# A change to a kernel

A Trainium2 kernel in raw Bass. Each change is traced through the code before it is run; then its result is given, and at the end why.

## The inputs

From the reference program:

~~~python
D_MODEL = 1024
BATCH = 1
SEQ = 256
DEPTH = 2
N_MEM = 256
DN_HEADS = 4
DN_HEAD_DIM = 128
DN_WIDTH = DN_HEADS * DN_HEAD_DIM
DN_CONV = 4
DN_CHUNK = 64
DA_HEADS = 8
DA_HEAD_DIM = 64
DA_WIDTH = DA_HEADS * DA_HEAD_DIM
DA_BRANCHES = ((128, 1), (512, 4), (2048, 16))
DA_BLOCK = 128
MIX_WIDTH = DN_WIDTH + DA_WIDTH
AB_IN = 4 * DN_WIDTH + 2 * DN_HEADS + 3 * DA_WIDTH
SC_WIDTH = D_MODEL
SC_CONV = 3
XA_HEADS = 4
XA_HEAD_DIM = D_MODEL // XA_HEADS
N_EXPERTS = 16
N_GROUPS = 4
EXPERTS_PER_GROUP = N_EXPERTS // N_GROUPS
TOP_K = 2
D_EXPERT = D_MODEL // 2
DEEPNORM_ALPHA = (2 * DEPTH) ** 0.25
DEEPNORM_BETA = (8 * DEPTH) ** -0.25
LN_EPS = 1e-5
RMS_EPS = 1e-6
N_EVEN = (DEPTH + 1) // 2
N_ODD = DEPTH // 2
kernel_name = 'hybrid_deltanet_dilated_shortconv_moe'
_drawn_inputs = setup_inputs
def setup_inputs(seed: int = 0) -> dict:
    key = jax.random.key(seed)
    ks = jax.random.split(key, 24)
    f32 = jnp.float32
    def nrm(k, shape, scale):
        return scale * jax.random.normal(k, shape, f32)
    d = D_MODEL
    dt = jnp.exp(jax.random.uniform(ks[5], (N_EVEN, DN_HEADS), f32, math.log(1e-3), math.log(1e-1)))
    return {
        'x': nrm(ks[0], (BATCH, SEQ, d), 1.0),
        'mem': nrm(ks[1], (BATCH, N_MEM, d), 1.0),
        'ab_w_in': nrm(ks[2], (N_EVEN, d, AB_IN), d ** -0.5),
        'ab_conv_w': nrm(ks[3], (N_EVEN, DN_CONV, 3 * DN_WIDTH), DN_CONV ** -0.5),
        'ab_a_log': jnp.log(jax.random.uniform(ks[4], (N_EVEN, DN_HEADS), f32, 1.0, 16.0)),
        'ab_dt_bias': dt + jnp.log(-jnp.expm1(-dt)),
        'ab_norm_w': 1.0 + nrm(ks[6], (N_EVEN, DN_HEAD_DIM), 0.02),
        'ab_w_out': nrm(ks[7], (N_EVEN, MIX_WIDTH, d), DEEPNORM_BETA * MIX_WIDTH ** -0.5),
        'sc_w_in': nrm(ks[8], (N_ODD, d, 3 * SC_WIDTH), d ** -0.5),
        'sc_conv_w': nrm(ks[9], (N_ODD, SC_CONV, SC_WIDTH), SC_CONV ** -0.5),
        'sc_w_out': nrm(ks[10], (N_ODD, SC_WIDTH, d), DEEPNORM_BETA * SC_WIDTH ** -0.5),
        'xa_w_q': nrm(ks[11], (DEPTH, d, d), d ** -0.5),
        'xa_w_kv': nrm(ks[12], (DEPTH, d, 2 * d), d ** -0.5),
        'xa_w_o': nrm(ks[13], (DEPTH, d, d), DEEPNORM_BETA * d ** -0.5),
        'router_w': nrm(ks[14], (d, N_EXPERTS), d ** -0.5),
        'router_b': nrm(ks[15], (N_EXPERTS,), 0.01),
        'moe_w_gate': nrm(ks[16], (DEPTH, N_EXPERTS, d, D_EXPERT), d ** -0.5),
        'moe_w_up': nrm(ks[17], (DEPTH, N_EXPERTS, d, D_EXPERT), d ** -0.5),
        'moe_w_down': nrm(ks[18], (DEPTH, N_EXPERTS, D_EXPERT, d), DEEPNORM_BETA * D_EXPERT ** -0.5),
        'ln_g': 1.0 + nrm(ks[19], (DEPTH, 3, d), 0.02),
        'ln_b': nrm(ks[20], (DEPTH, 3, d), 0.02),
    }
def setup_inputs(seed=0):
    import zlib
    import numpy as np
    out = dict(_drawn_inputs(seed))
    spreads = {}
    factors = {'ab_norm_w': 2.936}
    for name, (base, spread) in spreads.items():
        noise = np.random.default_rng([zlib.crc32(name.encode()), seed]).standard_normal(out[name].shape)
        drawn = base * np.exp(spread * noise) if base else spread * noise
        out[name] = __import__('jax').numpy.asarray(drawn.astype(out[name].dtype))
    for name, factor in factors.items():
        out[name] = (out[name] * factor).astype(out[name].dtype)
    return out
~~~

## The kernel

This version passes the check below. Parts that the changes do not touch are left out, as marked.

~~~python
from contextlib import ExitStack
import numpy as np
import concourse.bass as bass
from concourse import mybir
F32 = mybir.dt.float32
BF16 = mybir.dt.bfloat16
I32 = mybir.dt.int32
ALU = mybir.AluOpType
ACTF = mybir.ActivationFunctionType
AX = mybir.AxisListType.X
P = 128
PE, ACT, DVE, POOL = "pe", "act", "dve", "pool"
BANKS = 8
BANK = 512
NEG = -1.0e30
def trunk_steps():
    def transposed(kind, *who):
        return [(kind, *who, t, g) for t in range(2) for g in range(2)]
    def normed(l, s):
        out = []
        for t in range(2):
            out += [("ln_stats", l, s, t), ("ln_rstd", l, s, t), ("ln_norm", l, s, t)]
        for t in range(2):
            out += [("hT", l, s, t, g) for g in range(2)]
        return out + [("ln_h", l, s, t) for t in range(2)]
    def cross_kv(l):
        return ([("xk", l, m) for m in range(4)] + [("xv", l, half, t) for half in range(2) for t in range(2)])
    def cross(l):
        return [("xq", l, 0), ("xq", l, 1), ("xs", l, 0), ("xq", l, 2), ("xn", l, 0), ("xs", l, 1), ("xp", l, 0),
                ("xq", l, 3), ("xo", l, 0), ("xn", l, 1), ("xs", l, 2), ("xp", l, 1), ("xs", l, 3), ("xo", l, 1),
                ("xn", l, 2), ("xp", l, 2), ("y_first", l, 1, 0, 0), ("xn", l, 3), ("xo", l, 2), ("xp", l, 3),
                ("y_first", l, 1, 1, 0), ("xo", l, 3)]
    def projected(l, s):
        return [("y", l, s, half, t) for half in range(2) for t in range(2)]
    def projected_normed(l, s, *between):
        def ln(t):
            return [("ln_stats", l, s, t), ("ln_rstd", l, s, t), ("ln_norm", l, s, t)]
        def hT(t):
            return [("hT", l, s, t, g) for g in range(2)]
        return ([("y", l, s, 0, 0), ("y", l, s, 1, 0)] + ln(0) + [("y", l, s, 0, 1)] + hT(0) + [("y", l, s, 1, 1)] + ln(1)
                + list(between) + hT(1) + [("ln_h", l, s, t) for t in range(2)])
# ... lines 42 to 80 left out
TAKES = {
# ... lines 82 to 92 left out
EMPTIES = {"qkv": DVE, "rowg": DVE, "rowh": DVE, "xs": ACT}
def takes(step):
    if step[0] in ("xT", "memT", "hT"):
        return (PE, ACT) if step[-1] == 0 else (PE, DVE)
    return TAKES[step[0]]
def empties(step):
    return EMPTIES.get(step[0]) or takes(step)[-1]
def trunk_kernel(nc, x, mem, ab_w_in, ab_conv_w, ab_a_log, ab_dt_bias, ab_norm_w, ab_w_out, sc_w_in, sc_conv_w,
                 sc_w_out, xa_w_q, xa_w_kv, xa_w_o, router_w, router_b, moe_w_gate, moe_w_up, moe_w_down,
                 ln_g, ln_b, out):
    _, T, D = x.shape
    NT = T // P
    KD = D // P
    DEPTH, E, _, F = moe_w_gate.shape
    NH = ab_a_log.shape[1]
    DH = ab_norm_w.shape[1]
    W = NH * DH
    NA = 8
    AH = W // NA
    XH = 4
    G = 4
    PAIRS = E // 2
    SLOTS = 64
    ALPHA = float((2 * DEPTH) ** 0.25)
    LN_EPS, RMS_EPS = 1e-5, 1e-6
    TAPS, STAPS = ab_conv_w.shape[1], sc_conv_w.shape[1]
# ... lines 119 to 124 left out
        assert s not in count, s
# ... lines 126 to 129 left out
    bank_of, before = {}, {}
# ... lines 131 to 142 left out
    def cols(w, c0):
        return w[:, c0:c0 + BANK].rearrange("(k p) n -> p k n", p=P)
    XW = [xa_w_q[l] for l in range(DEPTH)]
    q0, z0, ba0, d0 = 0, 3 * W, 4 * W, 4 * W + 2 * NH
    slot_reader = {}
    stream = []
    def slot(src, *readers):
        for r in readers:
            slot_reader.setdefault(r, []).append(len(stream))
        stream.append((src, readers[-1]))
    def experts_slots(l):
        for _ in range(3 * E):
            stream.append(None)
# ... lines 156 to 163 left out
    def out_slots(w, l, s):
        for half in range(2):
            slot(cols(w, half * BANK), ("y", l, s, half, 0), ("y", l, s, half, 1))
    def k_slot(l, m):
        slot(cols(xa_w_kv[l], m * BANK), ("xk", l, 2 * m), ("xk", l, 2 * m + 1))
    def v_slot(l, half):
        slot(cols(xa_w_kv[l], D + half * BANK), ("xv", l, half, 0), ("xv", l, half, 1))
    def q_slots(l):
        for m in range(2):
            slot(cols(xa_w_q[l], m * BANK), ("xq", l, 2 * m), ("xq", l, 2 * m + 1))
# ... lines 174 to 181 left out
    first_expert_slot = [len(stream)]
# ... lines 183 to 185 left out
        for kind, part in (("sc_c", 1), ("sc_h", 2), ("sc_b", 0)):
# ... lines 187 to 194 left out
    RING = 6
    with ExitStack() as ctx:
        def sb(name, shape, dt=F32):
            return ctx.enter_context(nc.sbuf_tensor(name, shape, dt))
        def sem(name):
            return ctx.enter_context(nc.semaphore(name))
        ps = ctx.enter_context(nc.psum_tensor("ps", [P, BANKS, BANK], F32))
        ring = sb("ring", [P, RING, KD * BANK])
        h = sb("h", [P, NT, D])
        hn = sb("hn", [P, NT, D])
        hT = sb("hT", [P, KD, T])
# ... lines 206 to 220 left out
        ARENA = 15900
        arena = sb("arena", [P, ARENA])
        taken = [0]
        def carve(*shape, at=None):
            n = int(np.prod(shape))
            o = taken[0] if at is None else at
            taken[0] = max(taken[0], o + n)
            assert taken[0] <= ARENA, taken[0]
            v = arena[:, o:o + n]
            if len(shape) == 2:
                v = v.rearrange("p (a b) -> p a b", a=shape[0])
            if len(shape) == 3:
                v = v.rearrange("p (a b c) -> p a b c", a=shape[0], b=shape[1])
            return v
        qkv = carve(12, T)
        at_x = taken[0]
        X = carve(NT, NH, P)
        U = carve(NT, NH, P)
# ... lines 239 to 246 left out
        DU = carve(NT, NH, P)
        DL = carve(NT, NH, P)
# ... lines 249 to 268 left out
        kdz = gain.rearrange("p a b -> p (a b)").rearrange("p (a b) -> p a b", a=NA)
        catT = hn.rearrange("p a b -> p (a b)").rearrange("p (a b) -> p a b", a=KD)
        memtok = carve(NT, D, at=at_b)
        levels = sb("levels", [P, 7, P], BF16)
# ... lines 273 to 275 left out
        shutL = dpT[1][:, 0:P]
        di = carve(384, at=at_x).bitcast(I32)
        dj = carve(384, at=at_x + 384).bitcast(I32)
        df = carve(384, at=at_x + 768)
        dg = carve(384, at=at_x + 1152)
        taken_ab = taken[0]
        taken[0] = 0
        xkT = carve(KD, T)
        xv = carve(NT, D)
        lnb = carve(NT, 2, 6)
        lnm = carve(NT, 4)
        at_sc = taken[0]
        xqT = carve(KD, T)
        xoT = carve(KD, T)
        xpr = [carve(NT, T) for _ in range(2)]
        xpT = [carve(NT, T) for _ in range(2)]
        xmx = [carve(NT) for _ in range(2)]
        xden = [carve(NT) for _ in range(2)]
        xrec = [carve(NT) for _ in range(2)]
        sc_y = carve(KD, T, at=at_sc)
        sc_u = carve(4, T, at=at_sc + KD * T)
        sc_a = carve(4, T, at=at_sc + (KD + 4) * T)
        taken[0] = at_sc
        onehot = carve(NT, 2, SLOTS)
        gated = carve(NT, 2, SLOTS)
        gatedT = carve(T)
        xg = carve(D)
        xgT = carve(KD, P)
        silu = carve(F)
        hid = carve(F)
        hidT = carve(4, P)
        outp = carve(D)
        lg = carve(NT, E)
        sc = carve(NT, E)
        sel = carve(NT, E)
        gates = carve(NT, E)
        ta, tb, tc, oh1, posm = (carve(NT, E) for _ in range(5))
        hi, lo = carve(NT * G, 2), carve(NT * G, 2)
        g1, g2, g3, g4 = (carve(NT, G) for _ in range(4))
        s1, s2 = carve(NT), carve(NT)
        maxc = carve(4)
        lgT = carve(T)
        gidx = sb("gidx", [P, NT, G])
        eidx = sb("eidx", [P, NT, E])
        rounds = sb("rounds", [P, 1], I32)
        nexp = sb("nexp", [P, 1])
        steps_sem = {PE: sem("pe_steps"), ACT: sem("act_steps"), DVE: sem("dve_steps"), POOL: sem("pool_steps")}
        dve_own, act_own, pool_own = sem("dve_own"), sem("act_own"), sem("pool_own")
        slot_full = [sem(f"slot_full{i}") for i in range(RING)]
        x_in = [sem(f"x_in{t}") for t in range(NT)]
        mem_in, rows_in, wba_in, vec_in, gain_in = (
            sem(n) for n in ("mem_in", "rows_in", "wba_in", "vec_in", "gain_in"))
        decay_in = sem("decay_in")
        stored = sem("stored")
        rounds_known = sem("rounds_known")
        ex_pe, ex_act, ex_dve = sem("ex_pe"), sem("ex_act"), sem("ex_dve")
        of = [{n: sem(f"of{l}_{n}") for n in ("slots", "pe", "act", "dve", "shift", "end")} for l in range(DEPTH)]
        def at(engine, step):
            return steps_sem[engine], count[step][engine]
        PE_PAIR, ACT_PAIR, DVE_PAIR = 14, 6, 10
        PE_ALL, ACT_ALL, DVE_ALL = PAIRS * PE_PAIR, PAIRS * ACT_PAIR, PAIRS * DVE_PAIR + 1
        def first(p):
            return isinstance(p, int) and p == 0
        def last(p):
            return isinstance(p, int) and p == PAIRS - 1
        def n_pe(l, kind, p):
            if kind in ("X0", "X1", "XT0", "XT1") and first(p):
                return l * PE_ALL + 1 + ("X0", "X1", "XT0", "XT1").index(kind)
            if kind in ("G", "U"):
                return l * PE_ALL + PE_PAIR * p + (4 if first(p) else 0) + (1 if kind == "G" else 2)
            if kind[0] == "Y":
                if last(p):
                    return l * PE_ALL + PE_ALL - 4 + 1 + int(kind[1])
                return l * PE_ALL + PE_PAIR * (p + 1) + 3 + int(kind[1])
            if kind[0] == "X":
                return l * PE_ALL + PE_PAIR * (p - 1) + {"X0": 7, "X1": 8, "XT0": 11, "XT1": 12}[kind]
            return (l * PE_ALL + PE_PAIR * p + {"HT": 9, "PT": 10, "O0": 13, "O1": 14}[kind]
                    - ({"HT": 2, "PT": 2, "O0": 4, "O1": 4}[kind] if last(p) else 0))
        def n_act(l, kind, p):
            if kind in ("X0", "XT0") and first(p):
                return l * ACT_ALL + 1 + ("X0", "XT0").index(kind)
            if kind in ("X0", "XT0"):
                return l * ACT_ALL + ACT_PAIR * (p - 1) + {"X0": 4, "XT0": 6}[kind]
            return (l * ACT_ALL + ACT_PAIR * p + {"silu": 3, "HT": 5, "O0": 7, "O1": 8}[kind]
                    - ({"silu": 0, "HT": 1, "O0": 2, "O1": 2}[kind] if last(p) else 0))
        def n_dve(l, kind, p):
            if first(p) and kind in ("onehot", "X1", "XT1", "scaled"):
                return l * DVE_ALL + 1 + ("onehot", "X1", "XT1", "scaled").index(kind)
            if kind in ("onehot", "X1", "XT1"):
                return l * DVE_ALL + DVE_PAIR * (p - 1) + {"onehot": 2, "X1": 8, "XT1": 10}[kind] + (
                    4 if kind == "onehot" and isinstance(p, int) and p == 1 else 0)
            if kind[0] == "Y":
                if last(p):
                    return l * DVE_ALL + DVE_ALL - 4 + 1 + int(kind[1])
                return (l * DVE_ALL + DVE_PAIR * (p + 1) + 4 + int(kind[1])
                        - (1 if isinstance(p, int) and p == PAIRS - 2 else 0))
            return (l * DVE_ALL + DVE_PAIR * p + {"gated": 1, "hid": 3, "PT": 9}[kind]
                    + (4 if first(p) and kind != "PT" else 0)
                    - ({"gated": 0, "hid": 1, "PT": 2}[kind] if last(p) else 0))
        BK = {"G": 0, "U": 1, "X0": 2, "X1": 3, "XT0": 2, "XT1": 3, "HT": 4, "PT": 5, "O0": 6, "O1": 7,
              "Y0": 4, "Y1": 5, "Y2": 6, "Y3": 7}
        def ring_at(l, part, j):
            return (first_expert_slot[l] + 2 * part + j) % RING
        def uses_before(l, part, j):
            return (first_expert_slot[l] + 2 * part + j) // RING
        def wide(v):
            return v.rearrange("p (k n) -> p k n", k=KD)
        def tall(v):
            return v.rearrange("p (k n) -> p k n", k=4)
        block = ctx.enter_context(nc.Block())
        @block.sync
        def _(sp):
            def expert_src(l, part, e):
                w = (moe_w_gate, moe_w_up, moe_w_down)[part]
                return w[l, e].rearrange("(k p) n -> p k n", p=P)
            def expert_dst(l, part, j):
                s = ring[:, ring_at(l, part, j), :]
                return tall(s) if part == 2 else wide(s)
            def load_pair(l, p, free):
                for part in range(3):
                    if free:
                        sp.wait_ge(ex_pe, n_pe(l, ("G", "U", "O1")[part], p - 1))
                    for j in range(2):
                        if not free:
                            sp.wait_ge(*at(PE, stream[first_expert_slot[l] + 2 * part + j - RING][1]))
                        sp.dma_start(expert_dst(l, part, j), expert_src(l, part, 2 * p + j)).then_inc(
                            slot_full[ring_at(l, part, j)], 16)
            def overflow(l):
                sp.wait_ge(rounds_known, l + 1)
                nr = sp.value_load(rounds[0:1, 0:1], min_val=1, max_val=4)
                with sp.If(nr > 1):
                    sp.wait_ge(ex_pe, (l + 1) * PE_ALL)
                    with sp.Fori(1, nr) as b:
                        with sp.Fori(0, PAIRS) as p:
                            i = (b - 1) * PAIRS + p
                            sp.wait_ge(of[l]["dve"], i * 9 + 1)
                            for part in range(3):
                                for j in range(2):
                                    sp.dma_start(expert_dst(l, part, j), expert_src(l, part, 2 * p + j)).then_inc(
                                        of[l]["slots"], 16)
                    sp.wait_ge(of[l]["end"], 1)
            for t in range(NT):
                sp.dma_start(h[:, t, :], x[0].rearrange("(t p) d -> p t d", p=P)[:, t, :]).then_inc(x_in[t], 16)
            sp.dma_start(wba[:], ab_w_in[0][:, ba0:ba0 + 2 * NH].rearrange("(k p) n -> p k n", p=P)).then_inc(wba_in, 16)
            l = -1
            i = 0
            while i < len(stream):
                if i == 4:
                    sp.dma_start(memtok, mem[0].rearrange("(t p) d -> p t d", p=P)).then_inc(mem_in, 16)
                if stream[i] is None:
                    l += 1
                    load_pair(l, 0, False)
                    load_pair(l, 1, True)
                    with sp.Fori(2, PAIRS) as p:
                        load_pair(l, p, True)
                    overflow(l)
                    i += 3 * E
                    continue
                if i >= RING:
                    if stream[i - RING] is None:
                        j = i - RING - first_expert_slot[l]
                        part = (j % 6) // 2
                        sp.wait_ge(ex_pe, n_pe(l, ("G", "U", "O1")[part], PAIRS - 1))
                    else:
                        sp.wait_ge(*at(PE, stream[i - RING][1]))
                sp.dma_start(wide(ring[:, i % RING, :]), stream[i][0]).then_inc(slot_full[i % RING], 16)
                i += 1
            for t in range(NT):
                sp.wait_ge(*(at(DVE, ("last_h",)) if t else at(POOL, ("ln_h", 1, 2, 0))))
                sp.dma_start(out[0].rearrange("(t p) d -> p t d", p=P)[:, t, :], h[:, t, :]).then_inc(stored, 16)
            sp.wait_ge(stored, 16 * NT)
        @block.gpsimd
        def _(pool):
            own = [0]
            def link(ins):
                own[0] += 1
                ins.then_inc(pool_own, 1)
                pool.wait_ge(pool_own, own[0])
            def done(ins):
                ins.then_inc(steps_sem[POOL], 1)
            for step in steps:
                if POOL not in takes(step):
                    continue
                kind = step[0]
# ... lines 460 to 518 left out
        def _(act):
            own = [0]
            def link(ins):
                own[0] += 1
                ins.then_inc(act_own, 1)
                act.wait_ge(act_own, own[0])
            def done(ins):
                ins.then_inc(steps_sem[ACT], 1)
            def gains(l, s):
                for i, w in enumerate((ln_g, ln_b)):
                    act.dma_start(gain[:, i, :], w[l, s:s + 1, :].to_broadcast([P, D])).then_inc(gain_in, 16)
# ... lines 530 to 537 left out
            def experts(l):
                def gather_out(p):
                    act.wait_ge(ex_pe, n_pe(l, "X0", p))
                    nc.scalar.activation(xg[:, 0:BANK], ps[:, BK["X0"], :], ACTF.Copy).then_inc(ex_act, 1)
                def gatherT_out(p):
                    act.wait_ge(ex_pe, n_pe(l, "XT0", p))
                    for k in range(4):
                        ins = nc.scalar.activation(xgT[:, k, :], ps[:, BK["XT0"], k * P:(k + 1) * P], ACTF.Identity,
                                                   bias=bias_col(l, 1, k), scale=gain_col(l, 1, k))
                    ins.then_inc(ex_act, 1)
                def pair(p):
                    act.wait_ge(ex_pe, n_pe(l, "G", p))
                    if not first(p):
                        act.wait_ge(ex_dve, n_dve(l, "hid", p - 1))
                    nc.scalar.activation(silu, ps[:, BK["G"], :], ACTF.Silu).then_inc(ex_act, 1)
                    if not last(p):
                        gather_out(p + 1)
                    act.wait_ge(ex_pe, n_pe(l, "HT", p))
                    nc.scalar.activation(hidT, ps[:, BK["HT"], :].rearrange("p (a b) -> p a b", a=4),
                                         ACTF.Copy).then_inc(ex_act, 1)
                    if not last(p):
                        gatherT_out(p + 1)
                    for half in range(2):
                        act.wait_ge(ex_pe, n_pe(l, f"O{half}", p))
                        nc.scalar.activation(outp[:, half * BANK:(half + 1) * BANK], ps[:, BK[f"O{half}"], :],
                                             ACTF.Copy).then_inc(ex_act, 1)
                gather_out(0)
                gatherT_out(0)
                pair(0)
                with act.Fori(1, PAIRS - 1) as p:
                    pair(p)
                pair(PAIRS - 1)
                act.wait_ge(rounds_known, l + 1)
                nr = act.value_load(rounds[0:1, 0:1], min_val=1, max_val=4)
                with act.If(nr > 1):
                    with act.Fori(1, nr) as b:
                        with act.Fori(0, PAIRS) as p:
                            act.wait_ge(of[l]["pe"], ((b - 1) * PAIRS + p) * 7 + 4)
                            nc.scalar.activation(silu, ps[:, BK["G"], :], ACTF.Silu).then_inc(of[l]["act"], 1)
            def gain_col(l, s, k):
                c = (3 * l + s) * KD + k
                return par[:, 1, c:c + 1]
            def bias_col(l, s, k):
                c = 48 + (3 * l + s) * KD + k
                return par[:, 1, c:c + 1]
            def psum(step):
                return ps[:, bank_of[step], :]
            for n, seg in enumerate(segments):
                if n:
                    experts(n - 1)
                for step in seg:
# ... lines 589 to 738 left out
                    elif kind == "sc_c":
# ... lines 740 to 742 left out
                        if (half, m) == (0, 0):
                            for t in range(NT):
                                act.wait_ge(*at(DVE, ("hT", 0, 2, t, 1)))
                        done(nc.scalar.activation(sc_u[:, 2 * m:2 * m + 2, :], psum(step).rearrange("p (a b) -> p a b", a=2),
                                                  ACTF.Copy))
# ... lines 748 to 754 left out
        def _(dve):
            own = [0]
            V = nc.vector
            def link(ins):
                own[0] += 1
                ins.then_inc(dve_own, 1)
                dve.wait_ge(dve_own, own[0])
            def done(ins):
                ins.then_inc(steps_sem[DVE], 1)
            def gain_col(l, s, k):
                c = (3 * l + s) * KD + k
                return par[:, 1, c:c + 1]
            def bias_col(l, s, k):
                c = 48 + (3 * l + s) * KD + k
                return par[:, 1, c:c + 1]
            def psum(step):
                return ps[:, bank_of[step], :]
            def over_slots(v):
                return v.unsqueeze(3).to_broadcast([P, NT, 2, SLOTS])
            def slots_over():
                return slot_no[:].unsqueeze(1).unsqueeze(1).to_broadcast([P, NT, 2, SLOTS])
            def build_onehot(p):
                return V.tensor_tensor(onehot, slots_over(), over_slots(posm[:, :, bass.ds(2 * p, 2)]), ALU.is_equal)
            def gathered_cols(l, bank, k0):
                for k in range(4):
                    ins = V.tensor_scalar(xgT[:, k0 + k, :], ps[:, bank, k * P:(k + 1) * P],
                                          gain_col(l, 1, k0 + k), bias_col(l, 1, k0 + k), ALU.mult, ALU.add)
                return ins
            def experts(l):
                def gather_out(p):
                    dve.wait_ge(ex_pe, n_pe(l, "X1", p))
                    V.tensor_copy(xg[:, BANK:D], ps[:, BK["X1"], :]).then_inc(ex_dve, 1)
                def gatherT_out(p):
                    dve.wait_ge(ex_pe, n_pe(l, "XT1", p))
                    gathered_cols(l, BK["XT1"], 4).then_inc(ex_dve, 1)
                def add_out(p):
                    for i in range(4):
                        t, half = i // 2, i % 2
                        dve.wait_ge(ex_pe, n_pe(l, f"Y{i}", p))
                        hv = h[:, t, half * BANK:(half + 1) * BANK]
                        V.tensor_tensor(hv, hv, ps[:, BK[f"Y{i}"], :], ALU.add).then_inc(ex_dve, 1)
                def pair(p):
                    if not first(p):
                        dve.wait_ge(ex_pe, n_pe(l, "PT", p - 1))
                    dve.wait_ge(ex_dve, n_dve(l, "onehot", p))
                    V.tensor_tensor(gated, onehot, over_slots(gates[:, :, bass.ds(2 * p, 2)]),
                                    ALU.mult).then_inc(ex_dve, 1)
                    if not last(p):
                        dve.wait_ge(ex_dve, n_dve(l, "gated", p))
                        dve.wait_ge(ex_pe, n_pe(l, "X1", p))
                        build_onehot(p + 1).then_inc(ex_dve, 1)
                    dve.wait_ge(ex_act, n_act(l, "silu", p))
                    dve.wait_ge(ex_pe, n_pe(l, "U", p))
                    V.tensor_tensor(hid, silu, ps[:, BK["U"], :], ALU.mult).then_inc(ex_dve, 1)
                    if not first(p):
                        add_out(p - 1)
                    if not last(p):
                        gather_out(p + 1)
                    dve.wait_ge(ex_pe, n_pe(l, "PT", p))
                    V.tensor_copy(gatedT, ps[:, BK["PT"], 0:T]).then_inc(ex_dve, 1)
                    if not last(p):
                        gatherT_out(p + 1)
# ... lines 817 to 837 left out
                with dve.If(nr > 1):
                    o = of[l]
                    V.memset(maxc[:, 1:2], 0.0).then_inc(o["dve"], 1)
                    with dve.Fori(1, nr) as b:
                        V.tensor_scalar(posm, posm, float(-SLOTS), None, ALU.add).then_inc(o["shift"], 1)
                        with dve.Fori(0, PAIRS) as p:
# ... lines 844 to 852 left out
                            dve.wait_ge(o["pe"], n_p + 1)
                            V.tensor_copy(xg.rearrange("p (a b) -> p a b", a=2), ps[:, 2:4, :]).then_inc(o["dve"], 1)
                            dve.wait_ge(o["pe"], n_p + 2)
                            gathered_cols(l, BK["XT0"], 0)
# ... lines 857 to 860 left out
                            dve.wait_ge(o["pe"], n_p + 4)
                            V.tensor_tensor(hid, silu, ps[:, BK["U"], :], ALU.mult).then_inc(o["dve"], 1)
                            dve.wait_ge(o["pe"], n_p + 5)
                            V.tensor_copy(hidT, ps[:, BK["HT"], :].rearrange("p (a b) -> p a b", a=4)).then_inc(o["dve"], 1)
                            dve.wait_ge(o["pe"], n_p + 6)
                            V.tensor_copy(outp.rearrange("p (a b) -> p a b", a=2), ps[:, 6:8, :]).then_inc(o["dve"], 1)
                            dve.wait_ge(o["pe"], n_p + 7)
                            for t in range(NT):
# ... lines 869 to 873 left out
            for n, seg in enumerate(segments):
                if n:
                    experts(n - 1)
                for step in seg:
# ... lines 878 to 932 left out
                            def tap(k):
                                return par[:, 0, k * 12 + c:k * 12 + c + 1]
# ... lines 935 to 1088 left out
                    elif kind == "xp":
                        _, l, hd = step
                        b = hd % 2
                        if hd >= 2:
                            dve.wait_ge(*at(PE, ("xo", l, hd - 2)))
                        done(V.tensor_copy(xpT[b], psum(step).rearrange("p (a b) -> p a b", a=NT)))
                    elif kind == "route":
# ... lines 1096 to 1107 left out
                    elif kind == "route_top":
# ... lines 1109 to 1118 left out
                        link(V.tensor_tensor(g1, g1, g2, ALU.add))
                        def first_max(mark, v, weights, n, top, tmp):
                            link(V.tensor_reduce(top, v, AX, ALU.max))
                            link(V.tensor_tensor(tmp, v, top.unsqueeze(2).to_broadcast([P, NT, n]), ALU.is_equal))
                            link(V.tensor_tensor(tmp, tmp, weights, ALU.mult))
                            link(V.tensor_reduce(top, tmp, AX, ALU.max))
                            link(V.tensor_tensor(mark, tmp, top.unsqueeze(2).to_broadcast([P, NT, n]), ALU.is_equal))
# ... lines 1126 to 1147 left out
                    elif kind == "sc_h":
# ... lines 1149 to 1152 left out
                        for i in range(2):
                            c = 2 * m + i
                            def tap(k):
                                return par[:, 0, 48 + k * KD + 4 * half + c:48 + k * KD + 4 * half + c + 1]
                            src, dst = sc_u[:, c, :], sc_a[:, c, :]
                            link(V.tensor_scalar(dst, src, tap(STAPS - 1), None, ALU.mult))
                            for k in range(1, STAPS):
                                ins = V.scalar_tensor_tensor(dst[:, k:], src[:, :T - k], tap(STAPS - 1 - k), dst[:, k:],
                                                             ALU.mult, ALU.add)
                                if k < STAPS - 1 or i == 0:
# ... lines 1163 to 1167 left out
                        done(V.tensor_tensor(sc_y[:, 4 * half + 2 * m:4 * half + 2 * m + 2, :],
                                             psum(step).rearrange("p (a b) -> p a b", a=2),
                                             sc_a[:, 2 * m:2 * m + 2, :], ALU.mult))
                    else:
                        raise AssertionError(kind)
        @block.tensor
        def _(pe):
            M = nc.tensor.matmul
            def done(ins):
                ins.then_inc(steps_sem[PE], 1)
            def arrived(step):
                for n in slot_reader[step]:
                    pe.wait_ge(slot_full[n % RING], 16 * (n // RING + 1))
                return wide(ring[:, slot_reader[step][-1] % RING, :])
            def chain(dst, pairs):
                for i, (a, b) in enumerate(pairs):
                    ins = M(dst, a, b, start=i == 0, stop=i == len(pairs) - 1)
                return ins
            def heads(dst, stationary, moving):
                for hd in range(NH):
                    ins = M(dst[:, hd * P:(hd + 1) * P], stationary(hd), moving(hd), start=True, stop=True)
                return ins
            def transposes(dst, srcs):
                for i, src in enumerate(srcs):
                    ins = nc.tensor.transpose(dst[:, i * P:(i + 1) * P], src, ident[:])
                return ins
            def by_feature(step, m, lhs, rhs):
                w = arrived(step)
                b = ps[:, bank_of[step], :]
                for i in range(2):
                    c = (2 * (m % 2) + i) * P
                    ins = chain(b[:, i * T:(i + 1) * T], [(w[:, k, c:c + P], rhs[:, k, :]) for k in range(KD)])
                done(ins)
            def by_token(step, src, t):
                w = arrived(step)
                done(chain(ps[:, bank_of[step], :], [(src[:, k, t * P:(t + 1) * P], w[:, k, :]) for k in range(KD)]))
            def early(s):
                return range(NH, NH + 3) if s == 0 else range(4)
            def have_hT(l, s):
                for t in range(NT):
                    pe.wait_ge(*at(ACT, ("hT", l, s, t, 0)))
                    pe.wait_ge(*at(DVE, ("hT", l, s, t, 1)))
            def slot_of(l, part, j):
                s = ring[:, ring_at(l, part, j), :]
                return tall(s) if part == 2 else wide(s)
            def gather(half, ):
                return chain(ps[:, BK[f"X{half}"], :],
                             [(onehot[:, t].rearrange("p a b -> p (a b)"), hn[:, t, half * BANK:(half + 1) * BANK])
                              for t in range(NT)])
            def gather_T(half):
                return transposes(ps[:, BK[f"XT{half}"], :],
                                  [xg[:, (4 * half + k) * P:(4 * half + k + 1) * P] for k in range(4)])
            def up_product(l, part):
                b = ps[:, BK["GU"[part]], :]
                for k in range(KD):
                    for j in range(2):
                        r = slice(j * SLOTS, (j + 1) * SLOTS)
                        ins = M(b[r, :], xgT[:, k, r], slot_of(l, part, j)[:, k, :], start=k == 0, stop=k == KD - 1)
                return ins
            def down_product(l, half):
                b = ps[:, BK[f"O{half}"], :]
                for k in range(4):
                    for j in range(2):
                        r = slice(j * SLOTS, (j + 1) * SLOTS)
                        ins = M(b[r, :], hidT[:, k, r], slot_of(l, 2, j)[:, k, half * BANK:(half + 1) * BANK],
                                start=k == 0, stop=k == 3)
                return ins
            def hidden_T():
                return transposes(ps[:, BK["HT"], :], [hid[:, k * P:(k + 1) * P] for k in range(4)])
            def gated_T():
                return transposes(ps[:, BK["PT"], :], [gated[:, t].rearrange("p a b -> p (a b)") for t in range(NT)])
            def scatter(i):
                t, half = i // 2, i % 2
                return M(ps[:, BK[f"Y{i}"], :], gatedT[:, t * P:(t + 1) * P], outp[:, half * BANK:(half + 1) * BANK],
                         start=True, stop=True)
            def experts(l):
                def weights(p, part):
                    for j in range(2):
                        pe.wait_ge(slot_full[ring_at(l, part, j)], 16 * (p + (uses_before(l, part, j) + 1)))
                def gathered(p):
                    pe.wait_ge(ex_dve, n_dve(l, "onehot", p))
                    if not first(p):
                        pe.wait_ge(ex_act, n_act(l, "XT0", p - 1))
                        pe.wait_ge(ex_dve, n_dve(l, "XT1", p - 1))
                    gather(0).then_inc(ex_pe, 1)
                    gather(1).then_inc(ex_pe, 1)
                def gathered_T(p):
                    pe.wait_ge(ex_act, n_act(l, "X0", p))
                    pe.wait_ge(ex_dve, n_dve(l, "X1", p))
                    gather_T(0).then_inc(ex_pe, 1)
                    gather_T(1).then_inc(ex_pe, 1)
                def scattered(p):
                    pe.wait_ge(ex_act, n_act(l, "O1", p))
                    pe.wait_ge(ex_dve, n_dve(l, "PT", p))
                    for i in range(4):
                        scatter(i).then_inc(ex_pe, 1)
                def pair(p):
                    pe.wait_ge(ex_act, n_act(l, "XT0", p))
                    pe.wait_ge(ex_dve, n_dve(l, "XT1", p))
                    weights(p, 0)
                    up_product(l, 0).then_inc(ex_pe, 1)
                    weights(p, 1)
                    up_product(l, 1).then_inc(ex_pe, 1)
                    if not first(p):
                        scattered(p - 1)
                    if not last(p):
                        gathered(p + 1)
                    pe.wait_ge(ex_dve, n_dve(l, "hid", p))
                    if not first(p):
                        pe.wait_ge(ex_dve, n_dve(l, "Y0", p - 1))
                    hidden_T().then_inc(ex_pe, 1)
                    if not first(p):
                        pe.wait_ge(ex_dve, n_dve(l, "Y1", p - 1))
                    gated_T().then_inc(ex_pe, 1)
                    if not last(p):
                        gathered_T(p + 1)
                    pe.wait_ge(ex_act, n_act(l, "HT", p))
                    weights(p, 2)
                    for half in range(2):
                        if not first(p):
                            pe.wait_ge(ex_dve, n_dve(l, f"Y{2 + half}", p - 1))
                        down_product(l, half).then_inc(ex_pe, 1)
                for s in segments[l][-12:]:
                    if PE in takes(s):
                        pe.wait_ge(*at(empties(s), s))
                gathered(0)
                gathered_T(0)
                pair(0)
                with pe.Fori(1, PAIRS - 1) as p:
                    pair(p)
                pair(PAIRS - 1)
                scattered(PAIRS - 1)
                pe.wait_ge(rounds_known, l + 1)
                nr = pe.value_load(rounds[0:1, 0:1], min_val=1, max_val=4)
                with pe.If(nr > 1):
                    o = of[l]
                    pe.wait_ge(ex_dve, (l + 1) * DVE_ALL)
                    with pe.Fori(1, nr) as b:
                        with pe.Fori(0, PAIRS) as p:
                            i = (b - 1) * PAIRS + p
                            n_d = i * 9 + 1
                            pe.wait_ge(o["dve"], n_d + 2)
                            gather(0)
# ... lines 1311 to 1317 left out
                            pe.wait_ge(o["slots"], (i + 1) * 96)
                            up_product(l, 0)
                            up_product(l, 1).then_inc(o["pe"], 1)
                            pe.wait_ge(o["dve"], n_d + 6)
                            hidden_T().then_inc(o["pe"], 1)
# ... lines 1323 to 1330 left out
            for n, seg in enumerate(segments):
                if n:
                    experts(n - 1)
                for step in seg:
# ... lines 1335 to 1339 left out
                    if prev == "experts":
                        bank = bank_of[step]
                        pe.wait_ge(*{0: (ex_act, n_act(n - 1, "silu", PAIRS - 1)), 1: (ex_dve, n_dve(n - 1, "hid", PAIRS - 1)),
                                     2: (ex_act, n_act(n - 1, "XT0", PAIRS - 1)), 3: (ex_dve, n_dve(n - 1, "XT1", PAIRS - 1)),
                                     }.get(bank, (ex_dve, n * DVE_ALL)))
# ... lines 1345 to 1474 left out
                    elif kind == "y_first":
                        _, l, s, half, t = step
                        pe.wait_ge(*at(ACT, ("xo", l, 1) if s else ("d_pv", 2)))
                        w = arrived(("y", l, s, half, t))
                        src = xoT if s else catT
# ... lines 1480 to 1482 left out
                    elif kind == "y" and ("y_first", *step[1:]) in count:
                        _, l, s, half, t = step
                        if s:
                            pe.wait_ge(*at(ACT, ("xo", l, XH - 1)))
                        else:
                            pe.wait_ge(*at(DVE, ("oT", t)))
# ... lines 1489 to 1495 left out
                    elif kind == "y":
# ... lines 1497 to 1502 left out
                        else:
                            src = xoT
                            pe.wait_ge(*at(ACT, ("xo", l, XH - 1)))
                        by_token(step, src, t)
                    elif kind == "hT":
# ... lines 1508 to 1544 left out
                    elif kind == "route":
                        l = step[1]
                        pe.wait_ge(vec_in, 48)
                        for t in range(NT):
                            pe.wait_ge(*at(ACT, ("hT", l, 1, t, 0)))
                            pe.wait_ge(*at(DVE, ("hT", l, 1, t, 1)))
                            ins = chain(b[0:E, t * P:(t + 1) * P], [(wr[:, k, :], hT[:, k, t * P:(t + 1) * P]) for k in range(KD)])
                        done(ins)
# ... lines 1553 to 1567 left out
_INS = ["x", "mem", "ab_w_in", "ab_conv_w", "ab_a_log", "ab_dt_bias", "ab_norm_w", "ab_w_out", "sc_w_in", "sc_conv_w",
        "sc_w_out", "xa_w_q", "xa_w_kv", "xa_w_o", "router_w", "router_b", "moe_w_gate", "moe_w_up", "moe_w_down",
        "ln_g", "ln_b"]
def kernel(**inputs):
# ... lines 1572 to 1575 left out
    for name in _INS:
        a = np.ascontiguousarray(inputs[name])
        arrays[f"in_{name}"] = a
        args.append(nc.dram_tensor(f"in_{name}", a.shape, mybir.dt.from_np(a.dtype), kind="ExternalInput").ap())
    shape = inputs["x"].shape
    result = nc.dram_tensor("out_h", shape, F32, kind="ExternalOutput").ap()
# ... lines 1582 to 1585 left out
~~~

## The check

Each version is built for the chip and then run in the instruction-level simulator with its race detector on. The run must end, and the outputs must be finite and agree with the reference within bounds. A version can fail by a data race, a semaphore race, a deadlock, NaN or inf, wrong values, a read of memory that it has not written, or a refusal by the build. The simulator fills memory that was never written with NaN and refuses most reads of bytes that still belong to an earlier tile.

## Change 1, to the kernel above

~~~diff
--- before.py
+++ after.py
@@ -285,8 +285,8 @@
         lnb = carve(NT, 2, 6)
         lnm = carve(NT, 4)
         at_sc = taken[0]
+        xoT = carve(KD, T)
         xqT = carve(KD, T)
-        xoT = carve(KD, T)
         xpr = [carve(NT, T) for _ in range(2)]
         xpT = [carve(NT, T) for _ in range(2)]
         xmx = [carve(NT) for _ in range(2)]
@@ -299,12 +299,13 @@
         onehot = carve(NT, 2, SLOTS)
         gated = carve(NT, 2, SLOTS)
         gatedT = carve(T)
-        xg = carve(D)
-        xgT = carve(KD, P)
-        silu = carve(F)
-        hid = carve(F)
         hidT = carve(4, P)
-        outp = carve(D)
+        silu = carve(F, at=KD * T)
+        hid = carve(F, at=KD * T + F)
+        outp = carve(D, at=KD * T + 2 * F)
+        spare = hT[:].rearrange("p k t -> p (k t)")
+        xg = spare[:, 0:D]
+        xgT = spare[:, D:2 * D].rearrange("p (k t) -> p k t", k=KD)
         lg = carve(NT, E)
         sc = carve(NT, E)
         sel = carve(NT, E)
@@ -315,6 +316,9 @@
         s1, s2 = carve(NT), carve(NT)
         maxc = carve(4)
         lgT = carve(T)
+        at_odd = ARENA - 2 * KD * BANK
+        assert taken[0] <= at_odd, (taken[0], at_odd)
+        odd_gate = carve(2, KD * BANK, at=at_odd)
         gidx = sb("gidx", [P, NT, G])
         eidx = sb("eidx", [P, NT, E])
         rounds = sb("rounds", [P, 1], I32)
@@ -322,6 +326,7 @@
         steps_sem = {PE: sem("pe_steps"), ACT: sem("act_steps"), DVE: sem("dve_steps"), POOL: sem("pool_steps")}
         dve_own, act_own, pool_own = sem("dve_own"), sem("act_own"), sem("pool_own")
         slot_full = [sem(f"slot_full{i}") for i in range(RING)]
+        odd_full = [sem(f"odd_full{j}") for j in range(2)]
         x_in = [sem(f"x_in{t}") for t in range(NT)]
         mem_in, rows_in, wba_in, vec_in, gain_in = (
             sem(n) for n in ("mem_in", "rows_in", "wba_in", "vec_in", "gain_in"))
@@ -376,8 +381,17 @@
               "Y0": 4, "Y1": 5, "Y2": 6, "Y3": 7}
         def ring_at(l, part, j):
             return (first_expert_slot[l] + 2 * part + j) % RING
-        def uses_before(l, part, j):
-            return (first_expert_slot[l] + 2 * part + j) // RING
+        fill_no, uses_before, fills = {}, {}, [0] * RING
+        for n, entry in enumerate(stream):
+            if entry is not None:
+                fills[n % RING] += 1
+                fill_no[n] = fills[n % RING]
+            elif n in first_expert_slot:
+                l = first_expert_slot.index(n)
+                for part in range(3):
+                    for j in range(2):
+                        uses_before[l, part, j] = fills[ring_at(l, part, j)]
+                        fills[ring_at(l, part, j)] += PAIRS if part else PAIRS // 2
         def wide(v):
             return v.rearrange("p (k n) -> p k n", k=KD)
         def tall(v):
@@ -391,15 +405,21 @@
             def expert_dst(l, part, j):
                 s = ring[:, ring_at(l, part, j), :]
                 return tall(s) if part == 2 else wide(s)
-            def load_pair(l, p, free):
-                for part in range(3):
-                    if free:
-                        sp.wait_ge(ex_pe, n_pe(l, ("G", "U", "O1")[part], p - 1))
-                    for j in range(2):
-                        if not free:
-                            sp.wait_ge(*at(PE, stream[first_expert_slot[l] + 2 * part + j - RING][1]))
-                        sp.dma_start(expert_dst(l, part, j), expert_src(l, part, 2 * p + j)).then_inc(
-                            slot_full[ring_at(l, part, j)], 16)
+            def load(l, part, p, odd=False):
+                for j in range(2):
+                    dst, full = (wide(odd_gate[:, j, :]), odd_full[j]) if odd else (
+                        expert_dst(l, part, j), slot_full[ring_at(l, part, j)])
+                    if first(p):
+                        sp.wait_ge(*at(PE, stream[first_expert_slot[l] + 2 * part + j - RING][1]))
+                    sp.dma_start(dst, expert_src(l, part, 2 * p + j)).then_inc(full, 16)
+            def load_next(l, p, odd):
+                if not last(p):
+                    sp.wait_ge(ex_pe, n_pe(l, "G", p - 1))
+                    load(l, 0, p + 1, not odd)
+                sp.wait_ge(ex_pe, n_pe(l, "U", p - 1))
+                load(l, 1, p)
+                sp.wait_ge(ex_pe, n_pe(l, "O1", p - 1))
+                load(l, 2, p)
             def overflow(l):
                 sp.wait_ge(rounds_known, l + 1)
                 nr = sp.value_load(rounds[0:1, 0:1], min_val=1, max_val=4)
@@ -424,10 +444,15 @@
                     sp.dma_start(memtok, mem[0].rearrange("(t p) d -> p t d", p=P)).then_inc(mem_in, 16)
                 if stream[i] is None:
                     l += 1
-                    load_pair(l, 0, False)
-                    load_pair(l, 1, True)
-                    with sp.Fori(2, PAIRS) as p:
-                        load_pair(l, p, True)
+                    load(l, 0, 0)
+                    load(l, 1, 0)
+                    sp.wait_ge(*at(PE, ("xo", l, XH - 1)))
+                    load(l, 0, 1, True)
+                    load(l, 2, 0)
+                    with sp.Fori(0, PAIRS // 2 - 1) as q:
+                        load_next(l, 2 * q + 1, True)
+                        load_next(l, 2 * q + 2, False)
+                    load_next(l, PAIRS - 1, True)
                     overflow(l)
                     i += 3 * E
                     continue
@@ -435,7 +460,7 @@
                     if stream[i - RING] is None:
                         j = i - RING - first_expert_slot[l]
                         part = (j % 6) // 2
-                        sp.wait_ge(ex_pe, n_pe(l, ("G", "U", "O1")[part], PAIRS - 1))
+                        sp.wait_ge(ex_pe, n_pe(l, ("G", "U", "O1")[part], PAIRS - 1 if part else PAIRS - 2))
                     else:
                         sp.wait_ge(*at(PE, stream[i - RING][1]))
                 sp.dma_start(wide(ring[:, i % RING, :]), stream[i][0]).then_inc(slot_full[i % RING], 16)
@@ -1177,7 +1202,7 @@
                 ins.then_inc(steps_sem[PE], 1)
             def arrived(step):
                 for n in slot_reader[step]:
-                    pe.wait_ge(slot_full[n % RING], 16 * (n // RING + 1))
+                    pe.wait_ge(slot_full[n % RING], 16 * fill_no[n])
                 return wide(ring[:, slot_reader[step][-1] % RING, :])
             def chain(dst, pairs):
                 for i, (a, b) in enumerate(pairs):
@@ -1217,12 +1242,13 @@
             def gather_T(half):
                 return transposes(ps[:, BK[f"XT{half}"], :],
                                   [xg[:, (4 * half + k) * P:(4 * half + k + 1) * P] for k in range(4)])
-            def up_product(l, part):
+            def up_product(l, part, odd=False):
+                w = [wide(odd_gate[:, j, :]) if odd and part == 0 else slot_of(l, part, j) for j in range(2)]
                 b = ps[:, BK["GU"[part]], :]
                 for k in range(KD):
                     for j in range(2):
                         r = slice(j * SLOTS, (j + 1) * SLOTS)
-                        ins = M(b[r, :], xgT[:, k, r], slot_of(l, part, j)[:, k, :], start=k == 0, stop=k == KD - 1)
+                        ins = M(b[r, :], xgT[:, k, r], w[j][:, k, :], start=k == 0, stop=k == KD - 1)
                 return ins
             def down_product(l, half):
                 b = ps[:, BK[f"O{half}"], :]
@@ -1241,9 +1267,15 @@
                 return M(ps[:, BK[f"Y{i}"], :], gatedT[:, t * P:(t + 1) * P], outp[:, half * BANK:(half + 1) * BANK],
                          start=True, stop=True)
             def experts(l):
-                def weights(p, part):
+                def weights(part, n):
                     for j in range(2):
-                        pe.wait_ge(slot_full[ring_at(l, part, j)], 16 * (p + (uses_before(l, part, j) + 1)))
+                        pe.wait_ge(slot_full[ring_at(l, part, j)], 16 * (n + (uses_before[l, part, j] + 1)))
+                def gate_weights(odd, turn):
+                    if odd:
+                        for j in range(2):
+                            pe.wait_ge(odd_full[j], 16 * (turn + (l * (PAIRS // 2) + 1)))
+                    else:
+                        weights(0, turn)
                 def gathered(p):
                     pe.wait_ge(ex_dve, n_dve(l, "onehot", p))
                     if not first(p):
@@ -1261,12 +1293,12 @@
                     pe.wait_ge(ex_dve, n_dve(l, "PT", p))
                     for i in range(4):
                         scatter(i).then_inc(ex_pe, 1)
-                def pair(p):
+                def pair(p, odd, turn):
                     pe.wait_ge(ex_act, n_act(l, "XT0", p))
                     pe.wait_ge(ex_dve, n_dve(l, "XT1", p))
-                    weights(p, 0)
-                    up_product(l, 0).then_inc(ex_pe, 1)
-                    weights(p, 1)
+                    gate_weights(odd, turn)
+                    up_product(l, 0, odd).then_inc(ex_pe, 1)
+                    weights(1, p)
                     up_product(l, 1).then_inc(ex_pe, 1)
                     if not first(p):
                         scattered(p - 1)
@@ -1282,7 +1314,7 @@
                     if not last(p):
                         gathered_T(p + 1)
                     pe.wait_ge(ex_act, n_act(l, "HT", p))
-                    weights(p, 2)
+                    weights(2, p)
                     for half in range(2):
                         if not first(p):
                             pe.wait_ge(ex_dve, n_dve(l, f"Y{2 + half}", p - 1))
@@ -1292,10 +1324,11 @@
                         pe.wait_ge(*at(empties(s), s))
                 gathered(0)
                 gathered_T(0)
-                pair(0)
-                with pe.Fori(1, PAIRS - 1) as p:
-                    pair(p)
-                pair(PAIRS - 1)
+                pair(0, False, 0)
+                with pe.Fori(0, PAIRS // 2 - 1) as q:
+                    pair(2 * q + 1, True, q)
+                    pair(2 * q + 2, False, q + 1)
+                pair(PAIRS - 1, True, PAIRS // 2 - 1)
                 scattered(PAIRS - 1)
                 pe.wait_ge(rounds_known, l + 1)
                 nr = pe.value_load(rounds[0:1, 0:1], min_val=1, max_val=4)
~~~

### Trace

1. Hunks in order.
 - Arena: `xoT` and `xqT` swap places.
 - Arena: `silu`, `hid`, `outp` move to offsets 2048, 2560, 3072. `xg` and `xgT` become views of `hT`.
 - Arena: `odd_gate`, 2 x 4096 floats at the arena's end.
 - Semaphores: `odd_full[0..1]` is new. `uses_before` becomes a table, and `fill_no` is new.
 - SP: `load_pair` becomes `load` and `load_next`. The pair loop becomes `Fori(0, 3)` over two pairs a trip. The reuse wait after the experts changes for part 0.
 - PE: `arrived`, `up_product`, `weights`, `gate_weights`, `pair` and its loop change to match.

2. Arena numbers. `xkT` is 0..2048, `xv` 2048..4096, `lnb` and `lnm` end at 4128, which is `at_sc`. `xoT` is 4128..6176, `xqT` 6176..8224, and `xpr` and `xpT` reach 10272. Expert carves: `onehot` 4128, `gated` 4384, `gatedT` 4640, `hidT` 4896..5408. The small tables with `lgT` add 616 and end at 6024. `at_odd` is 15900 - 8192 = 7708, so the assertion holds, and `odd_gate` ends exactly at 15900.

3. Does `odd_gate` hit live data when first loaded? It covers the tail of `xqT`, plus `xpr` and `xpT`. The load follows `sp.wait_ge(*at(PE, ("xo", l, XH - 1)))`. In the printed `cross` list `xo` of head 3 is last, and it consumes `xpT`, which depends on every earlier use of these buffers. `xoT`, still to be read by the `y` steps, ends at 6176. That wait suffices for the attention buffers.

4. Are `onehot`, `lg` and the others written over `xoT` too early? They depend on the route product, which PE issues after all `y` products of that sublayer. The Trainium skill's TensorE page states that MATMULs start and complete in program order, so the route's semaphore covers the `xoT` reads.

5. Can `xg` and `xgT` in `hT` overwrite unread features? ACT's first write follows `act.wait_ge(ex_pe, n_pe(l, "X0", p))`, DVE's follows X1, and both gathers come after the route matmuls on PE. Later `hT` steps write only after PE transposes that follow the experts' PE reads. The printed lines order both directions.

6. `silu`, `hid` and `outp` cover `xv`. The layer's own `xo` reads precede G on PE. Whether layer 1's `xv` is computed before layer 0's experts is decided in the left-out part of `trunk_steps`; no finding rests on it.

7. Semaphore counts for fills. Even pairs 0, 2, 4, 6 fill the ring gate slot 4 times, and `fills += PAIRS // 2` is 4. U and down add 8. PE waits with turns 0; then q + 1 = 1, 2, 3 for pairs 2, 4, 6. Odd pairs 1, 3, 5, 7 use turns 0, 1, 2, 3, and layer 1 adds 4. The counts agree. After the experts, the gate slot waits for G of pair 6, its last ring user, as it should.

8. PE's loop. In trip q = 0, `pair(2 * q + 1, True, q)` is a runtime pair 1, as pair 1 was in the earlier `Fori(1, PAIRS - 1)`. Its `p - 1` waits use HT, PT, O1 and Y counts. For instance, O1 of ACT for p - 1 = 0 is 8 and PT of DVE is 9, with no first-pair correction needed. `hid` is asked for 1 and up, `onehot` for 2 and up. PE's counts hold.

9. SP's loop needs the same check. Are the `n_pe` values right when `p - 1` is zero at run time? `first(p)` is `isinstance(p, int) and p == 0`, and `n_pe` for G and U is
`l * PE_ALL + PE_PAIR * p + (4 if first(p) else 0) + (1 if kind == "G" else 2)`.
PE's increments for layer 0 are X0 = 1, X1 = 2, XT0 = 3, XT1 = 4, then G of pair 0 = 5 and U = 6. With integer 0 the function gives 5 and 6.

10. Before the change, `load_pair(l, 1, True)` passed integer 1, so `p - 1` was integer 0, and the `Fori(2, PAIRS)` loop began at runtime pair 1. Now `load_next(l, 2 * q + 1, True)` is inside `sp.Fori(0, PAIRS // 2 - 1)`. In trip q = 0, `p - 1` is a runtime expression worth 0, so `first` is False and the 4 is not added.

11. Trip q = 0 by hand, layer 0.
 - `sp.wait_ge(ex_pe, n_pe(l, "G", p - 1))` waits for 0 + 0 + 1 = 1, which X0 of pair 0 satisfies.
 - `load(l, 0, p + 1, not odd)` has p + 1 = 2 and odd False, so it writes pair 2's gates into `expert_dst(l, 0, j)`, the ring slots holding pair 0's gates.
 - The U wait is 2, met by X1. Then `load(l, 1, p)` writes pair 1's up weights over pair 0's.
 - O1 gives 14, its proper count.
 Trip q = 0's second call has p - 1 = 1: G is 15, correct. The last static call has p - 1 = 6: 85, correct.

12. Does something else hold SP until pair 0 has read? PE computes G of pair 0 as its fifth increment, after gathers, two PSUM evacuations and transposes. SP's lines between are `load(l, 2, 0)`, whose `first(p)` waits concern earlier ring readers, and the waits for 1 and 2. None involves G or U. So the DMA write of pair 2's gates is unordered with `up_product(l, 0, odd)` of pair 0, and likewise for the up weights.

13. The new write is also unordered with the first fill of the same slot. SP never waits for `slot_full` there, and X0 needs no expert weight. The Trainium skill's DMA page says two DMAs through the same engine are not ordered and that the completion semaphore must be waited on. The two fills also share `slot_full`, so PE's wait for the first 16 can be met by a mix of increments, a semaphore race as a second symptom. Layer 1 repeats this with `PE_ALL` added to both sides.

14. Weighing. Layout, counts and PE's turns close on printed lines, apart from the unseen placement of layer 1's `xv`. SP's first loop trip uses waits 4 too low, on every run. The earliest conflict is the DMA into the gate slots against pair 0's fill and PE read. A data race is forecast, ahead of the semaphore race and of wrong values.

Verdict before the run: it fails with a data race (chance of passing: 4 in 100).

### Result

The version failed with a data race.

~~~text
RaceCondition: Single-core race (core 0)
WRITE(ring) without proper synchronization with prior op WRITE(ring) that updates slot_full0 to 64, but this WRITE only waited on slot_full0 >= 48. Both are SDMA packets (numbered per (queue, engine) ring, over the whole run, in the order their producers registered them): prior is packets on HWDGE queue of SP (qSPDynamicHW) engines 0,1,2,3,4,5,6,7,8,9,10,11,12,13,14,15 (#22 on engine 0); current is packets on HWDGE queue of SP (qSPDynamicHW) engines 0,1,2,3,4,5,6,7,8,9,10,11,12,13,14,15 (#30 on engine 0): same ring (engine 0), but no packet from #22 up to (not including) #30 carries DMB or WB, [cut]
Prior Instruction I-87 :  SP DMACopy wait:S[pe_steps]>=120 out=[dt.float32@ring_set:[[24576, 128], [512, 8], [1, 512]]] in=[dt.float32@in_moe_w_gate_set:[[512, 128], [65536, 8], [1, 512]]] queue=qSPDynamicHW mode=Copy oob_is_err=True cce_op=AluOpType.bypass single_packet=False ant_dge_precooked=True  update:S[slot_full0]+=16
Current Instruction I-121 :  SP DMACopy out=[dt.float32@ring_set:[[24576, 128], [512, 8], [1, 512]], R64[SP_bcreg0_lo:SP_bcreg0_hi]] in=[dt.float32@in_moe_w_gate_set:R[SP_tmp_119][[512, 128], [65536, 8], [1, 512]], R64[SP_bcreg0_lo:SP_bcreg0_hi]] queue=qSPDynamicHW mode=Copy oob_is_err=True cce_op=AluOpType.bypass single_packet=False ant_dge_precooked=True  update:S[slot_full0]+=16
~~~

## Trying a fix

Steps 10 to 13 found it. I-87, waiting pe_steps>=120, is the even-gate fill taking slot_full0 to 64. I-121 is the refill, with only slot_full0 >= 48 known, because G was awaited at 1 instead of 5. Pair 1 needs an integer p; pair 2 goes with it to keep the alternation.

~~~diff
--- before.py
+++ after.py
@@ -450,5 +450,7 @@
                     load(l, 0, 1, True)
                     load(l, 2, 0)
-                    with sp.Fori(0, PAIRS // 2 - 1) as q:
+                    load_next(l, 1, True)
+                    load_next(l, 2, False)
+                    with sp.Fori(1, PAIRS // 2 - 1) as q:
                         load_next(l, 2 * q + 1, True)
                         load_next(l, 2 * q + 2, False)
~~~

Pair 1 now waits for G = 5, U = 6 and O1 = 14; the loop keeps pairs 3 to 6 and its waits start at G of pair 2. Fill counts and turns stay equal, and each wait names products whose weights are already requested, so no deadlock appears. The remaining risk is an overlap hidden by the first fault, chiefly silu, hid and outp over xv if layer 1's xv comes early, or an alias in left-out lines. Chance of passing: 86 in 100.

The patched version passed the check.

The run confirms that integer `p` for pairs 1 and 2 removes the reported race, and no other fault shows behind it. The patched version was not run on a chip. It cures the fault: the G and U waits rise to the counts that already were meant, and no new wait is added. `odd_gate` and the alternation stay, and the price is two more calls outside the loop. Nothing printed shows whether `nr > 1` occurs with these inputs, so the pass may not exercise the overflow branch's new aliases. PE's loop also reaches pair 1 at run time, but its formulas need no first-pair correction for `p - 1`, so nothing is owed there.

## Why change 1 failed

The rule is in `n_pe`: the correction `(4 if first(p) else 0)` needs a Python integer, because `first(p)` tests `isinstance(p, int) and p == 0`. Before the change the call for pair 1 stood outside the loop and the loop began at pair 2, so the missing 4 was never due there. A wait for G orders both the fill and its read, since PE waits for that fill before G. The hazard would exist on a chip too, though none was run: the Trainium skill's DMA page says two DMAs are unordered without the completion semaphore, and the overwritten weights may still be unread.

The trace in hindsight. Steps 9 to 11 decided it. Step 13 foresaw the pair that the message names, fill against fill.

Step 8, "Its `p - 1` waits use HT": PE waits for HT of `p`, never of `p - 1`; its counts hold all the same. Step 10, "loop began at runtime pair 1": `Fori(2, PAIRS)` began at pair 2, whose `p - 1` is 1. Step 11, "The last static call has p - 1 = 6: 85": that call skips the G wait because of `last(p)`; it waits for U at 86 and O1 at 98. Step 12, "two PSUM evacuations": G of pair 0 comes after four, X0, X1, XT0 and XT1, since `pair` waits for the last two as well. SP's lines between the first gate fill and the refill also include `load(l, 1, 0)`, the wait for `xo` and `load(l, 0, 1, True)`. None of them waits for G or U, so the step's conclusion stands. Step 14, "waits 4 too low": true of G and U in the call for pair 1, in both layers. That call's O1 wait and all the waits of the call for pair 2 were right.

The semaphore race of step 13 is not in the message; the patched version lacks it, since the second fill follows PE's wait for the first. Steps 4, 5 and 6 rest partly on left-out step order and route code. The patched version keeps their layout, and its pass answers those doubts for the simulator only.

To carry over. When calls move from unrolled code into a runtime loop, recount every semaphore threshold whose formula tests for a Python integer, on each trip where the index takes the tested value, including derived indices such as `p - 1`. Here that was the first trip.
